# A change to a kernel

A Trainium2 kernel in raw Bass. Each change is traced through the code before it is run; then its result is given, and at the end why.

## The inputs

From the reference program:

~~~python
D_MODEL = 1024
BATCH = 1
SEQ = 512
DEPTH = 1
GRID_W = 64
CTX_LEN = 256
D_MIX = D_MODEL
RET_HEADS = 4
RET_WIDTH = D_MIX // 2
RET_DK = RET_WIDTH // RET_HEADS
RET_DV = RET_WIDTH // RET_HEADS
GLA_HEADS = 4
GLA_WIDTH = D_MIX - RET_WIDTH
GLA_DV = GLA_WIDTH // GLA_HEADS
GLA_DK = GLA_DV // 2
GLA_RANK = 16
GLA_GATE_NORM = 16.0
CHUNK = 64
ROPE_BASE = 10000.0
N_KEYS = 128
N_EXPERTS = N_KEYS * N_KEYS
PEER_HEADS = 8
PEER_TOPK = 16
PEER_DQ = 256
PEER_BLOCK = 128
N_MOD = 6
EPS = 1e-6
IN_SIZES = (RET_WIDTH, RET_WIDTH, RET_WIDTH, RET_WIDTH,
            GLA_HEADS * GLA_DK, GLA_HEADS * GLA_DK, GLA_WIDTH, GLA_WIDTH,
            GLA_RANK, GLA_RANK)
IN_COLS = sum(IN_SIZES)
F32 = jnp.float32
PLE_DIM = 256
D_MIX_2 = D_MODEL
CONV_WIDTH = D_MIX_2 // 2
CONV_HEADS = 8
POOL_WIDTH = D_MIX_2 - CONV_WIDTH
POOL_WINDOWS = (2, 4, 8, 16)
POOL_GROUP = POOL_WIDTH // len(POOL_WINDOWS)
IN_PROJ_WIDTH = 3 * CONV_WIDTH + POOL_WIDTH
CONV_K = 3
PEER_QDIM = 256
def setup_inputs(seed=0):
    out = dict(first_inputs(seed))
    for name, value in second_inputs(seed + 1).items():
        if name != "x":
            out[name + "_2"] = value
    return out
def setup_inputs(seed=0):
    import zlib
    import numpy as np
    out = dict(_drawn_inputs(seed))
    spreads = {}
    factors = {'norm1_w': 2.829,
     'gla_gk_bias_f': 3.721,
     'gla_gk_bias_b': 3.542,
     'g_ple_2': 7.811,
     'norm2_w': 2.708}
    for name, (base, spread) in spreads.items():
        noise = np.random.default_rng([zlib.crc32(name.encode()), seed]).standard_normal(out[name].shape)
        drawn = base * np.exp(spread * noise) if base else spread * noise
        out[name] = __import__('jax').numpy.asarray(drawn.astype(out[name].dtype))
    for name, factor in factors.items():
        out[name] = (out[name] * factor).astype(out[name].dtype)
    return out
~~~

## The kernel

This version passes the check below. Parts that the changes do not touch are left out, as marked.

~~~python
import numpy as np
from contextlib import ExitStack
import concourse.bass as bass
from concourse import mybir
P = 128
F32 = mybir.dt.float32
U32 = mybir.dt.uint32
ALU = mybir.AluOpType
ACT = mybir.ActivationFunctionType
AX_X = mybir.AxisListType.X
D = 1024
KT = D // P
L = 512
TT = L // P
# ... lines 15 to 25 left out
CW = 512
RING = 3
FWD, BWD = 0, 1
PH = 8
TOPK = 16
NKEYS = 128
PQ = PH * 2 * P
SLOTS = 8
IDX_SLOTS = 4
V_CREDIT = 64
N_HEADS = TT * PH
# ... lines 37 to 47 left out
C_IDENT, C_COS, C_SIN = 0, 128, 640
# ... lines 49 to 56 left out
N_CONST = C_GRP + 4
QUADS = P // 32
# ... lines 59 to 91 left out
    before = clock(batch - 1) if batch > 0 else U_LEAD - 1
# ... lines 93 to 132 left out
        self.bank, self.before, self.turn, self.last_in = [], [], 0, {}
    def add(self, name, who, bank=None):
        if bank is None:
            bank, self.turn = self.turn, (self.turn + 1) % 8
        self.bank.append(bank)
        self.before.append(self.last_in.get(bank))
        self.last_in[bank] = len(self.names)
        self.names.append(name)
        self.who.append(who)
        self.total[who] += 1
        self.rank.append(self.total[who])
# ... lines 144 to 147 left out
def plan_jobs():
    jobs = PsumJobs()
    def tile(name, t, banks=(None, None), engines="AD"):
        for half, (who, bank) in enumerate(zip(engines, banks)):
            jobs.add(("nt", name, t, half), who, bank)
# ... lines 153 to 219 left out
    for n in range(2):
        jobs.add(("wo", 0, n), "D")
# ... lines 222 to 224 left out
    jobs.add(("wo", 1, 0), "D")
    tile("n1", 0)
    jobs.add(("wo", 1, 1), "D", 7)
    for t, bank in ((2, 2), (3, 6)):
        for n in range(2):
            jobs.add(("wo", t, n), "D", bank + n)
# ... lines 231 to 240 left out
        jobs.add(("cb", j), "D", 4 + j)
    for g in range(4):
        jobs.add(("py", g), "A", g % 2)
    jobs.add(("wo2", 0, 0), "D", 6)
# ... lines 245 to 254 stand in the diff
    for n in range(2):
        jobs.add(("pyL", n), "A", 2 + n)
    jobs.add(("kT", 1, 3), "A", 6)
    for t, bank in ((1, 6), (2, 2), (3, 6)):
        for n in range(2):
            jobs.add(("wo2", t, n), "D", bank + n)
    for t in (1, 2, 3):
        tile("gf", t, (6, 7), "AA")
# ... lines 263 to 282 left out
def build(nc, a, consts, inv_counts, out):
    jobs = plan_jobs()
    with ExitStack() as ctx:
# ... lines 286 to 291 left out
        ring = sb("ring", [P, RING * KT * CW])
        const = sb("const", [P, N_CONST])
        row_a = sb("row_a", [P, D])
        row_b = sb("row_b", [P, D])
# ... lines 296 to 305 left out
        scr = sb("scr", [P, SCR])
# ... lines 307 to 310 left out
        def at(base, off, *dims):
            n = int(np.prod(dims))
            v = base[:, off:off + n]
            if len(dims) == 1:
                return v
            if len(dims) == 2:
                return v.rearrange("p (a b) -> p a b", b=dims[1])
            return v.rearrange("p (a b c) -> p a b c", b=dims[1], c=dims[2])
# ... lines 319 to 348 left out
        G = at(const, C_COS, L)
        G_mid, G_last, G_neg = at(const, C_AHEAD, L), at(const, C_AHEAD + 512, L), at(const, C_AHEAD + 1024, L)
        kc_exp, kcT = at(const, C_SIN, LC), at(const, C_SIN + LC, TC, P)
# ... lines 352 to 354 left out
        ret_sq = at(row_a, 0, 2, 512)
# ... lines 356 to 358 left out
        mod_rows = at(row_b, 0, 2, CW)[0:2]
        raw_keys = at(scr, 4096, PH, 2, P)
        u_rows = at(scr, 0, SLOTS, D)
        v_rows = [at(ring, D * k if k < SLOTS // 2 else 2 * KT * CW + D * (k - SLOTS // 2), D) for k in range(SLOTS)]
        w_q = at(scr, 8192, KT, PQ)
        v_more = [[at(scr, 0, D), at(scr, D, D), at(const, C_COS, D), at(const, C_AHEAD, D)],
                  [at(scr, D * k, D) for k in range(QUADS)]]
        spread = at(ring, KT * CW, 2, TOPK, 32)
        gate = at(ring, KT * CW + 1024, 2, QUADS, TOPK)
        weight = at(ring, KT * CW + 1152, 2, QUADS * 4, 4)
        idx_x = at(ring, KT * CW + 1280, QUADS * 4, 4)
# ... lines 370 to 373 left out
        kT = at(const, C_AHEAD, 2 * PH, P)
        score = at(const, C_COS, 2, 2, NKEYS)
        score_rest = at(const, C_COS + 512, 2, NKEYS)
        cand = at(const, C_COS + 768, TOPK, TOPK)
# ... lines 378 to 390 left out
        tile_diag = at(scr, o + 384, 3, P)
        key_i = sb("key_i", [P, 2, TOPK], U32)
        pos_i = sb("pos_i", [P, TOPK], U32)
        pos_ab = sb("pos_ab", [P, 2, TOPK], U32)
        idx = sb("idx", [P, IDX_SLOTS, TOPK], U32)
# ... lines 396 to 406 stand in the diff
        win = [at(work, 1170 + 392 * i, 392) for i in range(2)]
        inv_edge = at(const, C_TRI, 2, 4, PAD)
        pool_w = at(const, C_AHEAD + 1536, 4, P)
        w_ple, w_proj = w_q[:, :, 0:D], w_q[:, 0:2, D:2 * D]
        p_rows = w_q[:, 2, D:2 * D].rearrange("p (t d) -> p t d", d=256)
# ... lines 412 to 416 left out
        emptied = {"A": sem("act_emptied"), "D": sem("dve_emptied")}
        ident_in, const_in, vec_in, x_in, ctx_in, lg_in = sem("ident_in"), sem("const_in"), sem("vec_in"), sem("x_in"), sem("ctx_in"), sem("lg_in")
        lr_in, row_a_in, row_b_in = sem("lr_in"), sem("row_a_in"), sem("row_b_in")
# ... lines 420 to 438 left out
        late_step, late_pooled = sem("late_step"), sem("late_pooled")
        w_ple_in, w_taps_in, w_q_2_in = sem("w_ple_in"), sem("w_taps_in"), [sem(f"w_q_2_in{i}") for i in range(4)]
        ple_mul, out_ready = sem("ple_mul"), sem("out_ready")
        u_loaded = [sem(f"u_loaded{i}") for i in range(SLOTS)]
        v_loaded = [sem(f"v_loaded{i}") for i in range(SLOTS + QUADS)]
        u_used = sem("u_used")
        v_used = sem("v_used")
        x_cur_set, xn_ready = sem("x_cur_set"), sem("xn_ready")
# ... lines 447 to 451 left out
        idx_expanded, idx_moved, idx_packed = sem("idx_expanded"), sem("idx_moved"), sem("idx_packed")
        w_moved, w_packed = sem("w_moved"), sem("w_packed")
        x_added = sem("x_added")
        route_step = sem("route_step")
        sum_scaled = sem("sum_scaled")
        def full(eng, *name):
            n = jobs.number(*name)
            eng.wait_ge(bank_ready, n + 1)
            return psum[jobs.bank[n]]
        def empty(eng, *name):
            n = jobs.number(*name)
            eng.wait_ge(emptied[jobs.who[n]], jobs.rank[n])
# ... lines 464 to 466 left out
        def col_of(k):
            return (k % QUADS) * 4 + k // QUADS
# ... lines 469 to 472 left out
        def _(sp):
            wide = {"w_mod": a["w_mod"][0], "w_in": a["w_in"][0], "w_out": a["w_out"][0],
                    "w_o_2": a["w_o_2"][0]}
            def load_chunk(n):
# ... lines 477 to 482 left out
                else:
                    raw = at(ring, (n % RING) * KT * CW, 2 * PH, P)
# ... lines 485 to 496 left out
            sp.dma_start(lg[:, 0, 0:4], a["ret_decay_f"][0].partition_broadcast(P)).then_inc(lg_in, 16)
            sp.dma_start(lg[:, 0, 4:8], a["ret_decay_b"][0].partition_broadcast(P)).then_inc(lg_in, 16)
            load_chunk(3)
            sp.dma_start(const[:, P:], consts[:, P:]).then_inc(const_in, 16)
# ... lines 501 to 514 left out
            sp.dma_start(row_a[:, :], a["b_mod"][0, 2 * D:3 * D].partition_broadcast(P)).then_inc(row_a_in, 16)
            sp.dma_start(row_b[:, :], a["b_mod"][0, 5 * D:6 * D].partition_broadcast(P)).then_inc(row_b_in, 16)
# ... lines 517 to 524 left out
            all_empty(sp, "wo", TT - 1, 1)
            sp.dma_start(row_a[:, :], a["norm_f_w"].partition_broadcast(P)).then_inc(row_a_in, 16)
            sp.wait_ge(q_done, N_HEADS - PH // 2)
# ... lines 528 to 534 left out
            for i, edge in enumerate((slice(0, PAD), slice(L - PAD, L))):
                sp.dma_start(inv_edge[:, i, :, :], inv_counts[:, edge].partition_broadcast(P)).then_inc(inv_in, 16)
            sp.dma_start(pool_w, a["pool_w_2"][0].rearrange("g c d -> c g d")).then_inc(pool_w_in, 16)
            for col, batch in ((0, N_BATCH - 3), (CW, N_BATCH - 2)):
                sp.wait_ge(v_used, QUADS * (batch + 1) + V_CREDIT)
# ... lines 540 to 551 stand in the diff
            sp.dma_start(p_rows, a["p_2"][0, 0].rearrange("(t p) d -> p t d", p=P)).then_inc(p_in, 16)
            sp.dma_start(w_proj, a["w_ple_proj_2"][0].rearrange("(k p) n -> p k n", p=P)).then_inc(w_proj_in, 16)
            for t in range(TT):
                sp.wait_ge(out_ready, t + 1)
                sp.dma_start(out[0, t * P:(t + 1) * P, :], X[:, t, :]).then_inc(out_done, 16)
            sp.wait_ge(out_done, 16 * TT)
        @block.gpsimd
        def _(pool):
# ... lines 560 to 581 left out
            def gathers(layer, table_u, table_v, last_projection, beside={}):
                n0 = layer * N_HEADS
                up_rows = v_rows + v_more[layer]
                def u_gather(j, k):
                    n = n0 + j
# ... lines 587 to 589 left out
                    nc.gpsimd.indirect_dma_start(u_rows[:, k % SLOTS, :], None, table_u,
                                                 bass.IndirectOffsetOnAxis(idx[:, n % IDX_SLOTS, k:k + 1], 0)
                                                 ).then_inc(u_loaded[k % SLOTS], 16)
                def v_gather(j, k):
                    n = n0 + j
                    if k == 0:
                        pool.wait_ge(idx_packed, n + 1)
                    batch = (j * TOPK + k) // QUADS
                    slot = QUADS * v_set(batch) + k % QUADS
                    if batch != WIDE_FROM:
                        pool.wait_ge(v_used, n0 * TOPK + QUADS * v_last(batch) + k % QUADS + 1 + V_CREDIT)
                    nc.gpsimd.indirect_dma_start(up_rows[slot], None, table_v,
# ... lines 602 to 607 stand in the diff
                    if b == WIDE_FROM:
                        pool.wait_ge(u_used, (layer + 1) * N_ROWS + SLOTS)
                        pool.wait_ge(s_done, (layer + 1) * N_HEADS)
                        pool.wait_ge(routed, (layer + 1) * N_HEADS + 2)
                    for i in range(QUADS * b, QUADS * b + QUADS):
# ... lines 613 to 616 left out
                        beside[b]()
            def zero_pads():
                nc.gpsimd.memset(z_pad[:, 0:1], 0.0).then_inc(pads_zeroed, 1)
                for i in range(2):
                    nc.gpsimd.memset(u_pad[i][:, 0:PAD], 0.0).then_inc(pads_zeroed, 1)
# ... lines 622 to 629 stand in the diff
            state_pe = {"job": 0}
            def begin(*name):
                n = state_pe["job"]
                assert jobs.names[n] == name, (jobs.names[n], name)
                state_pe["job"] += 1
# ... lines 635 to 643 left out
            def tile_rows(name, t):
                i = DIAGS.index((name, t))
                pe.wait_ge(t_diag, i + 1)
                for half in range(2):
                    o = begin("nt", name, t, half)
                    for k in range(4):
                        c0 = (4 * half + k) * P
                        last = mm(o[:, k * P:(k + 1) * P], X[:, t, c0:c0 + P], tile_diag[:, i % 3, :], 0, 1)
                    last.then_inc(bank_ready, 1)
# ... lines 653 to 863 left out
            def peer(layer, start, beside):
                n0 = layer * N_HEADS
                up_rows = v_rows + v_more[layer]
                def scores_q(j):
                    n, h = n0 + j, j % PH
                    if h == 0:
                        pe.wait_ge(x_cur_set, n // PH + 1)
# ... lines 871 to 891 left out
                def block_rows():
                    for k in range(KT):
                        last = nc.tensor.transpose(psum[k // 4][:, (k % 4) * P:(k % 4 + 1) * P], x_cur[:, k, :], ident)
                    last.then_inc(xn_ready, 1)
# ... lines 896 to 899 left out
                def move_idx(j):
                    n = n0 + j
                    pe.wait_ge(idx_expanded, n + 1)
                    if j >= 2:
                        pe.wait_ge(w_packed, n - 1)
                    to_quads(psum[4 + n % 2], 0, idx_x).then_inc(idx_moved, 1)
                def move_weights(j):
                    n = n0 + j
                    pe.wait_ge(weighted, n + 1)
                    pe.wait_ge(s_copied, min(n + 3, n0 + N_HEADS))
                    pe.wait_ge(idx_packed, n + 1)
                    to_quads(psum[4 + n % 2], 2 * P, weight[:, n % 2, :, :]).then_inc(w_moved, 1)
                def add_up(batch):
                    n, h, b = n0 + batch // QUADS, batch // QUADS % PH, batch % QUADS
                    if h == 0 and b == 0:
                        pe.wait_ge(x_added, n // PH + 1)
                    pe.wait_ge(spread_set, n * TOPK + QUADS * (b + 1))
                    slot = QUADS * v_set(batch)
                    for g in range(QUADS):
                        pe.wait_ge(v_loaded[slot + g], 16 * v_round(layer, batch))
# ... lines 920 to 929 left out
                for batch in range(N_BATCH):
                    for m in heads_at(batch, 0):
                        if m % PH == 0 and m > 0:
                            pe.wait_ge(u_used, (n0 + m) * TOPK + SLOTS)
# ... lines 934 to 948 left out
            def start_first(scores, block_rows, move_idx):
# ... lines 950 to 959 left out
                block_rows()
                scores(1)
                project("wo", 1, w, (1,))
                move_idx(0)
                project("wo", 2, w)
                move_idx(1)
                scores(2)
                project("wo", 3, w)
                for half in range(2):
                    empty(pe, "wo", 2, half)
# ... lines 970 to 976 left out
            def first_cols():
                pe.wait_ge(w_taps_in, 16)
                for t in range(TT - 1):
                    for half in range(2):
                        empty(pe, "nt", "gm", t, half)
# ... lines 982 to 987 left out
            def early_pool(g):
# ... lines 989 to 991 left out
                pe.wait_ge(u_used, N_ROWS + SLOTS)
                mm(o[:, 0:EARLY], pool_w[:, g, :], mix[:, 4 + g, 0:EARLY], 0, 1).then_inc(bank_ready, 1)
            beside = {0: lambda: tile_rows("n1", 1), 2: lambda: tile_rows("n1", 2), 4: lambda: tile_rows("n1", 3),
                      94: lambda: tile_rows("gm", 0), 95: lambda: tile_rows("gm", 1), 100: lambda: tile_rows("gm", 2),
# ... lines 996 to 1004 left out
            def late_cols(name, c0):
                o = begin(name)
                for j in range(4):
                    last = mix_products(o[:, j * P:(j + 1) * P], c0 + j * P, slice(L - P, L))
                last.then_inc(bank_ready, 1)
            def start_second(scores, block_rows, move_idx):
# ... lines 1011 to 1014 left out
                    empty(pe, "py", j)
                project("wo2", 0, w, (0,))
                tile_rows("gm", TT - 1)
                use_chunk("w_o_2", CW)
# ... lines 1019 to 1041 stand in the diff
                    for g in (2 * n, 2 * n + 1):
                        last = mm(o[:, (g % 2) * LATE:(g % 2 + 1) * LATE], pool_w[:, g, :], mix[:, 4 + g, EARLY:L], 0, 1)
# ... lines 1044 to 1051 stand in the diff
                    empty(pe, "pyL", n)
                project("wo2", 2, w)
                move_idx(1)
                scores(2)
                project("wo2", 3, w)
                for half in range(2):
                    empty(pe, "wo2", 2, half)
# ... lines 1059 to 1064 left out
            def gate(t, n):
                if n == 0:
                    pe.wait_ge(w_ple_in, 16)
                    empty(pe, "nt", "gp", t, 0)
                    empty(pe, "nt", "gp", t, 1)
# ... lines 1070 to 1084 left out
            def third_rows():
                pe.wait_ge(u_used, 2 * N_ROWS + SLOTS)
                tile_rows("gp", 2)
            beside = {0: lambda: tile_rows("gf", 1), 2: lambda: tile_rows("gf", 2), 4: lambda: tile_rows("gf", 3),
                      94: lambda: tile_rows("gp", 0), 95: lambda: tile_rows("gp", 1), 96: lambda: p_cols(0), 97: lambda: p_cols(1),
# ... lines 1090 to 1093 left out
            tile_rows("gp", TT - 1)
# ... lines 1095 to 1098 left out
        def _(act):
            def copy_out(dst, *name, scale=1.0):
                o = full(act, *name)
                n = int(np.prod(dst.shape[1:]))
                src = o[0:dst.shape[0], 0:n]
                if len(dst.shape) == 3:
                    src = src.rearrange("p (a b) -> p a b", b=dst.shape[2])
                return nc.scalar.activation(dst, src, ACT.Copy, scale=scale)
# ... lines 1107 to 1118 left out
            def tile_out(name, t, gains, shifts):
                for half in range(2):
                    if jobs.who[jobs.number("nt", name, t, half)] == "A":
                        o = full(act, "nt", name, t, half)
                        for j in range(4):
                            k = 4 * half + j
                            ins = nc.scalar.activation(hT[:, k, t * P:(t + 1) * P], o[:, j * P:(j + 1) * P], ACT.Identity,
                                                       bias=shifts(k), scale=gains(k))
                        ins.then_inc(emptied["A"], 1)
# ... lines 1128 to 1165 left out
            for h in range(HEADS):
                copy_out(rkT[:, h, :], "rk", h, scale=RET_DK ** -0.5).then_inc(emptied["A"], 1)
            for h in range(HEADS):
                copy_out(rqT[:, h, :], "rq", h).then_inc(emptied["A"], 1)
            for g in range(2):
                copy_out(rkTc[:, 2 * g:2 * g + 2, :], "rkc", g, scale=RET_DK ** -0.5).then_inc(emptied["A"], 1)
            for t in range(TT):
                copy_out(rv[:, t, :], "rv", t).then_inc(emptied["A"], 1)
            for t in range(TC):
                copy_out(rvc[:, t, :], "rvc", t).then_inc(emptied["A"], 1)
            for h in range(HEADS):
                copy_out(o_ret[:, :, h * DV:(h + 1) * DV], "ro", h).then_inc(emptied["A"], 1)
# ... lines 1178 to 1184 left out
            for p in range(PAIRS):
                copy_out(gqT[:, p, :], "gq", p, scale=GLA_DK ** -0.5).then_inc(emptied["A"], 1)
# ... lines 1187 to 1194 left out
            for p in range(PAIRS):
                copy_out(gkT[:, p, :], "gk", p).then_inc(emptied["A"], 1)
            copy_out(gkTc, "gkc").then_inc(emptied["A"], 1)
            act.wait_ge(head_step, 2 * TT + 1)
            nc.scalar.activation(hstat[:, 2, 0:TT * HEADS], hstat[:, 1, 0:TT * HEADS], ACT.Sqrt).then_inc(head_root, 1)
            for t in range(0, TT, 2):
                copy_out(gv[:, t, :], "gv", t).then_inc(emptied["A"], 1)
            copy_out(gvc[:, 0, :], "gvc", 0).then_inc(emptied["A"], 1)
            for p in range(PAIRS):
                for d in (FWD, BWD):
# ... lines 1205 to 1215 left out
                    copy_out(ret_gate[:, i, :], "rg", i).then_inc(emptied["A"], 1)
                    copy_out(kcT, "kcT", p, d).then_inc(emptied["A"], 1)
                    copy_out(kdT[:, i, :, :], "kdT", p, d).then_inc(emptied["A"], 1)
            for h in range(HEADS):
                for d in (FWD, BWD):
                    copy_out(g_p[2 * h + d], "gs", h, d).then_inc(emptied["A"], 1)
# ... lines 1222 to 1234 left out
            for k in range(0, KT, 2):
                copy_out(yT[:, k, :], "yT", k).then_inc(emptied["A"], 1)
            def peer(layer, projection, rows, gelu_func, start, beside):
                n0 = layer * N_HEADS
                def rows_of(t):
                    nc.scalar.activation(x_cur, hT[:, :, t * P:(t + 1) * P], ACT.Copy).then_inc(x_cur_set, 1)
                def softmax_exp(j):
                    act.wait_ge(topped, n0 + j + 1)
                    nc.scalar.activation(exp_s, top2, ACT.Exp, bias=neg_max, accum_out=exp_sum).then_inc(exp_done, 1)
                def gelu_of(j):
                    n = n0 + j
                    act.wait_ge(u_used, n * TOPK + (TOPK + SLOTS))
# ... lines 1247 to 1287 left out
                for batch in range(N_BATCH):
# ... lines 1289 to 1292 left out
                    for j in heads_at(batch, SLOTS - 2 * TOPK + 4):
                        s_out(j)
                        if j % PH == PH - 1 and j + 1 < N_HEADS:
                            rows_of((j + 1) // PH)
                    if batch % QUADS == 3 and batch + 1 < N_BATCH:
                        spread_out((batch + 1) // QUADS)
                    if batch in beside:
                        beside[batch]()
            def start_first(rows_of, scores_out, softmax_exp):
                added("wo", 0)
                tile_square("n1", 0)
                tile_root("n1", 0)
                for g in range(4):
                    copy_out(kT[:, 4 * g:4 * g + 4, :], "kT", 0, g).then_inc(emptied["A"], 1)
                tile_out("n1", 0, in_gain, in_shift)
                empty(act, "nt", "n1", 0, 0)
                empty(act, "nt", "n1", 0, 1)
# ... lines 1310 to 1312 left out
                softmax_exp(0)
                softmax_exp(1)
                scores_out(2)
                added("wo", 1)
                tile_square("n1", 1)
                tile_root("n1", 1)
            no_shift = lambda k: 0.0
# ... lines 1320 to 1326 left out
            def gate_cols(j):
                if j >= 2:
                    empty(act, "cv", j - 2)
                copy_out(c_gate[:, j % 2, :], "cc", j).then_inc(emptied["A"], 1)
            def pool_cols(g):
# ... lines 1332 to 1335 left out
                copy_out(u_pad[g % 2][:, PAD:PAD + L - P], "pu", g).then_inc(emptied["A"], 1)
            def pool_rows(g):
                copy_out(yT[:, 4 + g, 0:EARLY], "py", g, scale=col("pool_scale_2", g)).then_inc(emptied["A"], 1)
            in_gain, in_shift = (lambda k: gain[:, 2, k:k + 1]), (lambda k: mod[:, 3 * KT + k, 0:1])
            act_after = {0: lambda: tile_out("n1", 1, in_gain, in_shift), 2: lambda: tile_out("n1", 2, in_gain, in_shift),
                         4: lambda: tile_out("n1", 3, in_gain, in_shift), 93: lambda: mid_squares("nf", (0, 1), (x_added, 3)), 94: lambda: mid_squares("gm", (0, 1), (x_new, 2)),
                         95: lambda: tile_out("gm", 0, mix_gain, no_shift), 96: lambda: tile_out("gm", 1, mix_gain, no_shift),
                         98: lambda: mid_squares("nf", (2,), (x_added, 4)), 99: lambda: mid_squares("gm", (2,), (x_new, 3)),
                         101: lambda: tile_out("gm", 2, mix_gain, no_shift)}
# ... lines 1345 to 1349 left out
            peer(0, "wo", "n1", ACT.Gelu, start_first, act_after)
            pool_rows(3)
            def start_second(rows_of, scores_out, softmax_exp):
                mid_squares("nf", (3,), (x_added, 1 + TT))
                mid_squares("gm", (3,), (x_new, TT))
                tile_out("gm", 3, mix_gain, no_shift)
                added("wo2", 0)
# ... lines 1357 to 1370 stand in the diff
                        last = nc.scalar.activation(yT[:, 4 + g, EARLY:L], o[:, (g % 2) * LATE:(g % 2 + 1) * LATE], ACT.Copy,
# ... lines 1372 to 1378 stand in the diff
                tile_square("gf", 1)
                tile_root("gf", 1)
                scores_out(2)
            ple_gain = lambda k: col("g_ple_2", k)
            def gates(t):
# ... lines 1384 to 1390 left out
            def p_out(k):
                copy_out(pT[:, k, :], "pT", k).then_inc(emptied["A"], 1)
            ffn_gain = lambda k: col("g_ffn_2", k)
            act_after = {0: lambda: tile_out("gf", 1, ffn_gain, no_shift), 2: lambda: tile_out("gf", 2, ffn_gain, no_shift),
                         4: lambda: tile_out("gf", 3, ffn_gain, no_shift), 93: lambda: mid_squares("gp", (0, 1), (x_added, TT + 3)),
                         95: lambda: tile_out("gp", 0, ple_gain, no_shift), 96: lambda: tile_out("gp", 1, ple_gain, no_shift),
                         97: lambda: p_out(0), 98: lambda: p_out(1), 99: lambda: mid_squares("gp", (2,), (x_added, TT + 4)),
                         100: lambda: gates(0), 102: lambda: tile_out("gp", 2, ple_gain, no_shift), 103: lambda: gated(0),
                         106: lambda: gates(1), 108: lambda: gated(1), 112: lambda: gates(2), 114: lambda: gated(2)}
            peer(1, "wo2", "gf", ACT.Gelu_apprx_tanh, start_second, act_after)
            mid_squares("gp", (3,), (x_added, 1 + 2 * TT))
            tile_out("gp", 3, ple_gain, no_shift)
# ... lines 1403 to 1405 left out
        def _(dve):
            V = nc.vector
            dve.sem_inc(u_used, SLOTS)
            dve.sem_inc(routed, 2)
            dve.sem_inc(x_added, 1)
# ... lines 1411 to 1421 left out
            def tile_rstd(name, t):
# ... lines 1423 to 1426 left out
                if (name, t) in DIAGS:
                    i = DIAGS.index((name, t))
                    if i >= 3:
                        full(dve, "nt", *DIAGS[i - 3], 1)
# ... lines 1431 to 1434 left out
            def tile_out(name, t, gains, shifts):
                o = full(dve, "nt", name, t, 1)
                for k in range(4):
                    dst, src = hT[:, 4 + k, t * P:(t + 1) * P], o[:, k * P:(k + 1) * P]
                    if shifts is None:
                        ins = V.tensor_scalar(dst, src, gains(4 + k), None, ALU.mult)
                    else:
                        ins = V.tensor_scalar(dst, src, gains(4 + k), shifts(4 + k), ALU.mult, ALU.add)
                ins.then_inc(emptied["D"], 1)
# ... lines 1444 to 1451 left out
                V.tensor_copy(mod_rows[:, c % 2, :], o[0:2, :]).then_inc(emptied["D"], 1)
# ... lines 1453 to 1464 left out
            V.tensor_copy(cols[:, :], o[:, 0:N_VEC]).then_inc(emptied["D"], 1)
# ... lines 1466 to 1500 left out
                    V.tensor_tensor(tmp, o[:, :], sin_t, ALU.mult).then_inc(emptied["D"], 1)
# ... lines 1502 to 1505 left out
            def masks(h):
# ... lines 1507 to 1511 left out
                V.tensor_tensor(m[:, 0, 384:512], m[:, 0, 384:512], const[:, C_TWICE:C_TWICE + P], ALU.mult).then_inc(mask_step, 1)
# ... lines 1513 to 1529 left out
                    V.tensor_tensor(r_p[:, j, :], o[:, :], m, ALU.mult).then_inc(emptied["D"], 1)
# ... lines 1531 to 1538 left out
                V.tensor_tensor(r, o[:, :], r, ALU.add).then_inc(emptied["D"], 1)
# ... lines 1540 to 1561 left out
                V.tensor_scalar(la[:, t, :], o[:, :], 0.0, 1.0 / GATE_NORM, ALU.min, ALU.mult).then_inc(emptied["D"], 1)
# ... lines 1563 to 1573 left out
                V.tensor_copy(gv[:, t, :], o[:, :]).then_inc(emptied["D"], 1)
            head_roots(0)
            o = full(dve, "gvc", 1)
            V.tensor_copy(gvc[:, 1, :], o[:, :]).then_inc(emptied["D"], 1)
# ... lines 1578 to 1587 left out
                    V.tensor_copy(G, o[:, :]).then_inc(emptied["D"], 1)
# ... lines 1589 to 1603 left out
                    V.tensor_copy(state[64:128, i, c, :], o[64:128, DV:2 * DV]).then_inc(emptied["D"], 1)
# ... lines 1605 to 1636 left out
                V.tensor_copy(yT[:, k, :], o[:, :]).then_inc(emptied["D"], 1)
            empty(dve, "g1", 1)
            dve.wait_ge(gains_done, 3)
            def add_projection(layer, name, t, halves=(0, 1)):
                for n in halves:
                    o, x = full(dve, name, t, n), X[:, t, n * CW:(n + 1) * CW]
                    if layer == 0:
                        V.tensor_tensor(o[:, :], o[:, :], row_a[:, n * CW:(n + 1) * CW], ALU.mult).then_inc(wo_mul, 1)
                        dve.wait_ge(wo_mul, 2 * t + n + 1)
                    V.tensor_tensor(x, o[:, :], x, ALU.add).then_inc(emptied["D"], 1)
            def peer(layer, projection, rows, start):
                n0 = layer * N_HEADS
                def route(j):
                    n, h = n0 + j, j % PH
                    step = [0]
                    def then(ins):
                        step[0] += 1
                        ins.then_inc(route_step, 1)
                    def after(k):
                        dve.wait_ge(route_step, k)
                    dve.wait_ge(s_copied, n + 1)
                    dve.sem_clear(route_step)
                    s = score[:, h % 2, :, :]
                    for half in range(2):
                        then(V.max(top1[:, half, 0:8], s[:, half, :]))
                    for half in range(2):
                        after(1 + half)
                        then(V.match_replace(score_rest[:, half, :], top1[:, half, 0:8], s[:, half, :], LOWEST))
                    for half in range(2):
                        then(V.max_index(key_i[:, half, 0:8], top1[:, half, 0:8], s[:, half, :]))
                    for half in range(2):
                        after(3 + half)
                        then(V.max(top1[:, half, 8:16], score_rest[:, half, :]))
                    after(8)
                    then(V.tensor_tensor(cand, top1[:, 0, :].unsqueeze(2).to_broadcast([P, TOPK, TOPK]),
                                         top1[:, 1, :].unsqueeze(1).to_broadcast([P, TOPK, TOPK]), ALU.add))
                    for half in range(2):
                        then(V.max_index(key_i[:, half, 8:16], top1[:, half, 8:16], score_rest[:, half, :]))
                    after(9)
                    flat = cand.rearrange("p a b -> p (a b)")
                    then(V.max(top2[:, 0:8], flat))
                    after(11)
                    then(V.tensor_copy(key_f.rearrange("p a b -> p (a b)"), key_i[:, :, :].rearrange("p a b -> p (a b)")))
                    after(12)
                    then(V.match_replace(cand_rest, top2[:, 0:8], flat, LOWEST))
                    then(V.max_index(pos_i[:, 0:8], top2[:, 0:8], flat))
                    after(14)
                    then(V.max(top2[:, 8:16], cand_rest))
                    then(V.tensor_scalar(neg_max, top2[:, 0:1], -1.0, None, ALU.mult))
                    after(17)
                    V.max_index(pos_i[:, 8:16], top2[:, 8:16], cand_rest).then_inc(topped, 1)
                def route_keys(j):
                    n, h = n0 + j, j % PH
                    step = [17]
                    def then(ins):
                        step[0] += 1
                        ins.then_inc(route_step, 1)
                    def after(k):
                        dve.wait_ge(route_step, k)
                    dve.wait_ge(topped, n + 1)
                    then(V.tensor_scalar(pos_ab[:, 0, :], pos_i[:, :], 4, None, ALU.logical_shift_right))
                    then(V.tensor_scalar(pos_ab[:, 1, :], pos_i[:, :], TOPK - 1, None, ALU.bitwise_and))
                    after(19)
                    hot = onehot.rearrange("p h k a -> p (h k) a")
                    then(V.tensor_tensor(hot, pos_ab[:, :, :].rearrange("p h k -> p (h k)").unsqueeze(2).to_broadcast([P, 2 * TOPK, TOPK]),
                                         const[:, C_IOTA:C_IOTA + TOPK].unsqueeze(1).to_broadcast([P, 2 * TOPK, TOPK]), ALU.is_equal))
                    after(20)
                    then(V.tensor_tensor(onehot, onehot, key_f.unsqueeze(2).to_broadcast([P, 2, TOPK, TOPK]), ALU.mult))
                    after(21)
                    then(V.tensor_reduce(picked.rearrange("p h k -> p (h k)"), hot, AX_X, ALU.add))
                    after(22)
                    then(V.scalar_tensor_tensor(idx_f, picked[:, 0, :], float(NKEYS), picked[:, 1, :], ALU.mult, ALU.add))
                    after(23)
                    V.tensor_copy(idx[:, h % IDX_SLOTS, :], idx_f).then_inc(routed, 1)
                    V.tensor_tensor(idx_x.rearrange("p (g q) s -> p g (q s)", g=QUADS),
                                    idx_f.unsqueeze(1).to_broadcast([P, QUADS, TOPK]), in_group, ALU.mult
                                    ).then_inc(idx_expanded, 1)
                def softmax(j):
                    n = n0 + j
# ... lines 1716 to 1718 left out
                    V.scalar_tensor_tensor(gate[:, n % 2, :, :], exp_s.unsqueeze(1).to_broadcast([P, QUADS, TOPK]), exp_inv,
                                           in_group, ALU.mult, ALU.mult).then_inc(route_step, 1)
                    dve.wait_ge(route_step, 25)
                def pack_idx(j):
                    n = n0 + j
                    dve.wait_ge(idx_moved, n + 1)
                    if n >= V_HEADS:
                        dve.wait_ge(v_used, (n + 1 - V_HEADS) * TOPK + V_CREDIT)
                    V.tensor_copy(idx_v[:, n % V_HEADS, :], psum[4 + n % 2][:, 0:TOPK]).then_inc(idx_packed, 1)
                def dot_products(j, ranks):
                    n = n0 + j
                    for k in ranks:
                        dve.wait_ge(u_loaded[k % SLOTS], n * (16 * TOPK // SLOTS) + 16 * (k // SLOTS + 1))
                        V.tensor_tensor_reduce(u_rows[:, k % SLOTS, :], u_rows[:, k % SLOTS, :], xn, 1.0, 0.0, ALU.mult,
                                               ALU.add, dots[:, n % 2, k:k + 1]).then_inc(u_used, 1)
                def weights(j):
                    n = n0 + j
                    dve.wait_ge(gelu_done, n + 1)
                    V.tensor_tensor(weight[:, n % 2, :, :].rearrange("p (g q) s -> p g (q s)", g=QUADS),
                                    gelu[:, n % 2, :].unsqueeze(1).to_broadcast([P, QUADS, TOPK]), gate[:, n % 2, :, :],
                                    ALU.mult).then_inc(weighted, 1)
                def dots_of(j, ranks):
                    for k in ranks:
                        dot_products(j, (k,))
                        for t in range(TT - 2):
                            if TOPK * j + k + 1 == u_issued(32 * (t + 1)) + 2:
                                add_output(layer, t)
                def head(j):
                    more = j + 1 < N_HEADS
                    if more:
                        route(j + 1)
                    weights(j - 1)
                    if j % PH == 0:
                        dve.wait_ge(xn_ready, (n0 + j) // PH + 1)
                    dots_of(j, range(QUADS))
                    if more:
                        route_keys(j + 1)
                    dots_of(j, range(QUADS, SLOTS))
                    if more:
                        softmax(j + 1)
# ... lines 1759 to 1771 stand in the diff
                    add_projection(layer, projection, 2)
                    weights(0)
                    route(2)
                    dot_products(1, range(QUADS))
                    route_keys(2)
                    add_projection(layer, projection, 3)
                    dot_products(1, range(QUADS, SLOTS))
                    tile_stats(rows, 2)
                    softmax(2)
                    dot_products(1, range(SLOTS, TOPK))
                    tile_stats(rows, 3)
                    pack_idx(2)
                start(route, route_keys, softmax, pack_idx)
                open_heads()
# ... lines 1786 to 1788 left out
            def add_output(layer, t):
                it = layer * TT + t
                dve.wait_ge(v_used, it * (PH * TOPK) + (PH * TOPK + V_CREDIT))
                if layer == 0:
                    V.tensor_tensor(peer_sum, peer_sum, row_b[:, :], ALU.mult).then_inc(sum_scaled, 1)
                    dve.wait_ge(sum_scaled, it + 1)
                V.tensor_tensor(X[:, t, :], peer_sum, X[:, t, :], ALU.add).then_inc(x_added, 1)
            def start_first(route, route_keys, softmax, pack_idx):
                gains, shifts = (lambda k: gain[:, 2, k:k + 1]), (lambda k: mod[:, 3 * KT + k, 0:1])
                add_projection(0, "wo", 0)
                tile_stats("n1", 0)
                gate_row("g2", 1, row_b, row_b_in)
                add_projection(0, "wo", 1, (0,))
                tile_out("n1", 0, gains, shifts)
                route(0)
                route_keys(0)
                softmax(0)
                pack_idx(0)
            mix_gain = lambda k: col("g_mix_2", k)
            def mid_final(tiles):
# ... lines 1809 to 1811 left out
                for t in tiles:
                    tile_final("nf", t, row_a[:, :], x_new)
# ... lines 1814 to 1818 left out
            peer(0, "wo", "n1", start_first)
            mid_final((0, 1))
            mid_stats("gm", (0, 1))
            tile_out("gm", 0, mix_gain, None)
            tile_out("gm", 1, mix_gain, None)
# ... lines 1824 to 1826 left out
            tile_out("gm", 2, mix_gain, None)
# ... lines 1828 to 1835 left out
                V.tensor_tensor(z[:, 1:1 + L - P], o[:, 0:L - P], c_gate[:, j % 2, :], ALU.mult).then_inc(emptied["D"], 1)
# ... lines 1837 to 1845 left out
            for g, w in enumerate(WINDOWS):
                empty(dve, "pu", g)
                V.tensor_copy(u_late[:, g, 0:16], u_pad[g % 2][:, EARLY:EARLY + 16]).then_inc(late_step, 1)
# ... lines 1849 to 1867 left out
                V.tensor_tensor(yT[:, j, 0:EARLY], o[:, 0:EARLY], mix[:, j, 0:EARLY], ALU.mult).then_inc(emptied["D"], 1)
# ... lines 1869 to 1871 left out
            def late_conv():
                empty(dve, "ccL")
                o = full(dve, "cvL")
                V.tensor_tensor(z_late[:, :, 9:9 + P], o.rearrange("p (j t) -> p j t", t=P), c_late, ALU.mult
                                ).then_inc(emptied["D"], 1)
                empty(dve, "cvL")
# ... lines 1878 to 1885 left out
            def late_pool():
                empty(dve, "puL")
                src, n = u_late, 152
                for level in range(4):
                    n -= 1 << level
                    src = src[:, (1 if level else 0):, :]
                    V.tensor_tensor(win_late[level], src[:, :, 0:n], src[:, :, 1 << level:n + (1 << level)], ALU.add
                                    ).then_inc(late_step, 1)
                    dve.wait_ge(late_step, 9 + level)
                    src = win_late[level]
                for g, w in enumerate(WINDOWS):
                    s0 = PAD - w // 2
                    V.tensor_tensor(mix[:, 4 + g, L - PAD:L], win_late[g][:, 0, s0 + P:s0 + LATE], inv_edge[:, 1, g, :],
                                    ALU.mult).then_inc(late_step, 1)
                    V.scalar_tensor_tensor(mix[:, 4 + g, EARLY:L - PAD], win_late[g][:, 0, s0:s0 + P], 1.0 / w,
                                           u_late[:, g, PAD:PAD + P], ALU.mult, ALU.subtract).then_inc(late_step, 1)
                dve.wait_ge(late_step, 20)
                V.tensor_tensor(mix[:, 4:8, L - PAD:L], mix[:, 4:8, L - PAD:L], u_late[:, :, PAD + P:PAD + LATE], ALU.subtract
                                ).then_inc(late_pooled, 1)
            def late_gate():
                full(dve, "cbL", 1)
                dve.wait_ge(conv_step, 24)
                for n in range(2):
                    o = full(dve, "cbL", n)
                    V.tensor_tensor(yT[:, 2 * n:2 * n + 2, EARLY:L], o[:, 0:2 * LATE].rearrange("p (j t) -> p j t", t=LATE),
                                    mix[:, 2 * n:2 * n + 2, EARLY:L], ALU.mult).then_inc(emptied["D"], 1)
            def start_second(route, route_keys, softmax, pack_idx):
                gains = lambda k: col("g_ffn_2", k)
                add_projection(1, "wo2", 0, (0,))
# ... lines 1915 to 1928 stand in the diff
                    empty(dve, "gate", t, n)
                    o, x = full(dve, "pp", t, n), X[:, t, n * CW:(n + 1) * CW]
                    V.tensor_tensor(o[:, :], o[:, :], ple_gate[:, t, n, :], ALU.mult).then_inc(ple_mul, 1)
                    dve.wait_ge(ple_mul, 2 * t + n + 1)
                    V.tensor_tensor(x, o[:, :], x, ALU.add).then_inc(emptied["D"], 1)
            def final(t):
                tile_mean("fin", t)
                tile_final("fin", t, row_b[:, :], out_ready)
            peer(1, "wo2", "gf", start_second)
            mid_stats("gp", (0, 1))
            tile_out("gp", 0, ple_gain, None)
            tile_out("gp", 1, ple_gain, None)
            add_output(1, 2)
            mid_stats("gp", (2,))
            dve.wait_ge(row_b_in, 32)
            add_gated(0)
            final(0)
            tile_out("gp", 2, ple_gain, None)
# ... lines 1947 to 1951 left out
            tile_out("gp", 3, ple_gain, None)
            add_gated(3)
            final(3)
_INPUTS = ["x", "c", "ctx", "c_ctx", "w_mod", "b_mod", "norm1_w", "norm2_w", "w_in", "ret_decay_f", "ret_decay_b",
# ... lines 1956 to 1958 left out
           "g_final_2"]
# ... lines 1960 to 1970 left out
~~~

## The check

Each version is built for the chip and then run in the instruction-level simulator with its race detector on. The run must end, and the outputs must be finite and agree with the reference within bounds. A version can fail by a data race, a semaphore race, a deadlock, NaN or inf, wrong values, a read of memory that it has not written, or a refusal by the build. The simulator fills memory that was never written with NaN and refuses most reads of bytes that still belong to an earlier tile.

## Change 1, to the kernel above

~~~diff
--- before.py
+++ after.py
@@ -245,10 +245,10 @@
     tile("gm", TT - 1, (0, 1))
     jobs.add(("wo2", 0, 1), "D", 7)
     jobs.add(("ccL",), "A", 4)
-    jobs.add(("cvL",), "D", 5)
+    tile("gf", 0, (0, 1))
     for g in range(3):
         jobs.add(("kT", 1, g), "A", 6 + g % 2)
-    tile("gf", 0, (0, 1))
+    jobs.add(("cvL",), "D", 5)
     jobs.add(("puL",), "A", 7)
     for n in range(2):
         jobs.add(("cbL", n), "D", 6 + n)
@@ -396,11 +396,10 @@
         idx_v = sb("idx_v", [P, V_HEADS, TOPK], U32)
         mix = at(scr, 4096, KT, L)
         w_in_2 = w_q
-        late_area = at(scr, 0, 2 * D)
         c_gate = at(scr, 2048, 2, L - P)
         z_late, u_late = at(scr, 2816, 4, 138), at(scr, 3368, 4, 152)
-        win_late = [at(late_area, 0, 4, 151), at(late_area, 604, 3, 149), at(late_area, 1051, 2, 145), at(late_area, 1341, 1, 137)]
-        c_late = at(late_area, 1478, 4, P)
+        win_late = [at(row_a, 0, 4, 151), at(row_b, 0, 3, 149), at(row_a, 604, 2, 145), at(row_b, 447, 1, 137)]
+        c_late = at(const, C_COS, 4, P)
         work = at(ring, KT * CW + 2048, 2048)
         z_pad = at(work, 0, 386)
         u_pad = [at(work, 386 + 392 * i, 392) for i in range(2)]
@@ -540,12 +539,12 @@
                 load_chunk(chunk_number("w_o_2", col))
             sp.wait_ge(v_used, N_ROWS + V_CREDIT)
             load_chunk(chunk_number("keys_2"))
-            sp.wait_ge(x_added, 1 + TT)
-            sp.dma_start(row_b[:, :], a["g_final_2"].partition_broadcast(P)).then_inc(row_b_in, 16)
             w_q_2_rows = a["w_q_2"][0].rearrange("(k p) n -> p k n", p=P)
             for i, last in enumerate((("ccL",), ("cvL",), ("puL",), ("cbL", 1))):
                 full(sp, *last)
                 sp.dma_start(w_q[:, :, i * CW:(i + 1) * CW], w_q_2_rows[:, :, i * CW:(i + 1) * CW]).then_inc(w_q_2_in[i], 16)
+            sp.wait_ge(late_pooled, 1)
+            sp.dma_start(row_b[:, :], a["g_final_2"].partition_broadcast(P)).then_inc(row_b_in, 16)
             sp.wait_ge(q_done, 2 * TT * PH - PH // 2)
             sp.dma_start(w_ple, a["w_ple_gate_2"][0].rearrange("(k p) n -> p k n", p=P)).then_inc(w_ple_in, 16)
             sp.wait_ge(q_done, 2 * TT * PH)
@@ -602,6 +601,11 @@
                                                  bass.IndirectOffsetOnAxis(idx_v[:, n % V_HEADS, col_of(k):col_of(k) + 1], 0)
                                                  ).then_inc(v_loaded[slot], 16)
                 for i in range(U_LEAD):
+                    if layer == 1 and i == 2:
+                        pool.wait_ge(late_pooled, 1)
+                    if layer == 1 and i == 4:
+                        empty(pool, "cbL", 1)
+                        full(pool, "pyL", 1)
                     u_gather(i // TOPK, i % TOPK)
                 full(pool, *last_projection)
                 for b in range(N_BATCH):
@@ -622,8 +626,6 @@
                 nc.gpsimd.memset(z_late[:, :, 137:138], 0.0).then_inc(pads_zeroed, 1)
                 nc.gpsimd.memset(u_late[:, :, 144:152], 0.0).then_inc(pads_zeroed, 1)
             gathers(0, a["peer_down"][0], a["peer_up"][0], ("wo", TT - 1, 1), {96: zero_pads})
-            empty(pool, "cbL", 1)
-            full(pool, "pyL", 1)
             gathers(1, a["expert_u_2"][0], a["expert_v_2"][0], ("wo2", TT - 1, 1))
         @block.tensor
         def _(pe):
@@ -1019,23 +1021,23 @@
                 project("wo2", 0, w, (1,))
                 all_empty(pe, "nt", "gm", TT - 1, 1)
                 late_cols("ccL", 0)
-                late_cols("cvL", CW)
+                tile_rows("gf", 0)
                 use_chunk("keys_2", 0)
                 raw = at(ring, (chunk_number("keys_2") % RING) * KT * CW, 2 * PH, P)
                 keys(1, raw, range(3))
-                tile_rows("gf", 0)
-                late_cols("puL", 2 * CW)
+                late_cols("cvL", CW)
                 pe.wait_ge(x_cur_set, TT + 1)
                 empty(pe, "ccL")
                 scores(0)
+                late_cols("puL", 2 * CW)
+                empty(pe, "nt", "gf", 0, 0)
+                empty(pe, "nt", "gf", 0, 1)
+                block_rows()
                 for n in range(2):
                     o = begin("cbL", n)
                     for j in range(2):
                         last = mix_products(o[:, j * LATE:(j + 1) * LATE], 3 * CW + (2 * n + j) * P, slice(EARLY, L))
                     last.then_inc(bank_ready, 1)
-                empty(pe, "nt", "gf", 0, 0)
-                empty(pe, "nt", "gf", 0, 1)
-                block_rows()
                 pe.wait_ge(late_pooled, 1)
                 for n in range(2):
                     o = begin("pyL", n)
@@ -1044,8 +1046,8 @@
                     last.then_inc(bank_ready, 1)
                 keys(1, raw, (3,))
                 empty(pe, "cvL")
+                move_idx(0)
                 scores(1)
-                move_idx(0)
                 project("wo2", 1, w)
                 for n in range(2):
                     empty(pe, "cbL", n)
@@ -1357,14 +1359,16 @@
                 tile_square("gf", 0)
                 tile_root("gf", 0)
                 copy_out(c_late, "ccL").then_inc(emptied["A"], 1)
+                tile_out("gf", 0, ffn_gain, no_shift)
                 for g in range(3):
                     copy_out(kT[:, 4 * g:4 * g + 4, :], "kT", 1, g).then_inc(emptied["A"], 1)
-                tile_out("gf", 0, ffn_gain, no_shift)
-                copy_out(u_late[:, :, 16:16 + P], "puL").then_inc(emptied["A"], 1)
                 empty(act, "nt", "gf", 0, 0)
                 empty(act, "nt", "gf", 0, 1)
                 rows_of(0)
+                empty(act, "cvL")
                 scores_out(0)
+                copy_out(u_late[:, :, 16:16 + P], "puL").then_inc(emptied["A"], 1)
+                softmax_exp(0)
                 for n in range(2):
                     o = full(act, "pyL", n)
                     for g in (2 * n, 2 * n + 1):
@@ -1372,7 +1376,6 @@
                                                     scale=col("pool_scale_2", g))
                     last.then_inc(emptied["A"], 1)
                 copy_out(kT[:, 12:16, :], "kT", 1, 3).then_inc(emptied["A"], 1)
-                softmax_exp(0)
                 scores_out(1)
                 softmax_exp(1)
                 added("wo2", 1)
@@ -1759,13 +1762,24 @@
                     dots_of(j, range(SLOTS, TOPK))
                     if more:
                         pack_idx(j + 1)
-                def open_heads():
+                def first_dots():
                     route(1)
                     route_keys(1)
-                    dve.wait_ge(xn_ready, n0 // PH + 1)
+                    dve.wait_ge(xn_ready, 1)
                     dot_products(0, range(SLOTS))
-                    add_projection(layer, projection, 1, (1,) if layer == 0 else (0, 1))
+                    add_projection(0, "wo", 1, (1,))
                     dot_products(0, range(SLOTS, TOPK))
+                def second_dots():
+                    dve.wait_ge(xn_ready, TT + 1)
+                    dot_products(0, range(QUADS))
+                    route(1)
+                    dot_products(0, range(QUADS, SLOTS))
+                    pack_idx(0)
+                    route_keys(1)
+                    dot_products(0, range(SLOTS, TOPK))
+                    add_projection(1, "wo2", 1)
+                def open_heads():
+                    (first_dots, second_dots)[layer]()
                     tile_stats(rows, 1)
                     softmax(1)
                     pack_idx(1)
@@ -1915,14 +1929,13 @@
                 tile_out("gm", 3, mix_gain, None)
                 add_projection(1, "wo2", 0, (1,))
                 tile_stats("gf", 0)
+                tile_out("gf", 0, gains, None)
                 late_conv()
-                tile_out("gf", 0, gains, None)
-                late_pool()
-                late_gate()
                 route(0)
                 route_keys(0)
+                late_pool()
                 softmax(0)
-                pack_idx(0)
+                late_gate()
             ple_gain = lambda k: col("g_ple_2", k)
             def add_gated(t):
                 for n in range(2):
~~~

### Trace

1. Diff in order.
- Jobs: `tile("gf", 0, (0, 1))` moves ahead of the kT jobs, and cvL (bank 5) moves behind them.
- Buffers: `win_late` goes to row_a/row_b and `c_late` to const at C_COS.
- SP: the second row_b load moves behind `late_pooled`.
- Pool: the cbL/pyL waits move inside the gather loop at i == 4, with `late_pooled` at i == 2.
- PE: gf 0 is earlier, cvL is after the keys, puL is after scores(0), block_rows is before cbL, and `move_idx(0)` is before `scores(1)`.
- ACT: gf 0 out is earlier, puL is after scores_out(0), `softmax_exp(0)` is before pyL, and `empty(act, "cvL")` is new.
- DVE: gf 0 out precedes late_conv, route(0) precedes late_pool, late_gate comes last, and `pack_idx(0)` moves into second_dots.

2. Job order against the engines. The list reads wo2 0 1, ccL, gf 0 (two halves), kT 0-2, cvL, puL, cbL 0-1, pyL 0-1, kT 3. PE issues wo2, ccL, tile_rows gf, keys range(3), cvL, puL, cbL, pyL, keys (3,), which matches, so the assert in begin holds. ACT ranks: ccL, gf half 0, kT 0-2, puL, pyL 0-1, kT 3; ACT's program has that order. DVE ranks: wo2 0 1, gf half 1, cvL, cbL 0-1, wo2 1; DVE runs add_projection, tile_out, late_conv, late_gate, later add_projection 1. No emptied count is misread.

3. Extents of the new areas. win_late[0] is 4*151 = 604 at row_a 0. win_late[2] is 2*145 = 290 at 604, ending at 894. win_late[1] is 3*149 = 447 at row_b 0. win_late[3] is 137 at 447, ending at 584. All are below 1024 and disjoint. Both inputs of each add start at partition 0 in SBUF, so the operands are legal.

4. Is row_a still live as norm_f_w? Its reader is `tile_final("nf", t, row_a[:, :], x_new)` on DVE. Tile 3's x_new feeds ACT's gm 3 square, which DVE waits for before start_second, so the overwrite is ordered after that read. Row_b's layer 0 reader is the `peer_sum` multiply, also on DVE and earlier. Layer 1's add_projection skips row_a. Where ACT puts its squares is left out.

5. Does g_final_2 land on win_late? SP now has `sp.wait_ge(late_pooled, 1)` before it. The late_pooled instruction follows every win_late read, after `dve.wait_ge(late_step, 20)`. The consumer still waits for row_b_in 32, and the load remains the second one, so 16 + 16 = 32.

6. c_late is C_COS, 512 floats, exactly `score` (2*2*128). Could scores_out(0) overwrite it before late_conv reads it? ACT has `empty(act, "cvL")` first, and that count rises on the very multiply that reads c_late. scores_out(1) follows in ACT's queue. route(0) writes score_rest at C_COS + 512 and cand at + 768, outside it. On the other side, layer 0's wide row at C_COS is read by PE before v_used, x_added, x_new and gm 3, and ccL is issued only after `all_empty(pe, "nt", "gm", TT - 1, 1)`. The overlay is ordered at both ends.

7. Early gathers. Slots 0 and 1 are scr 0..2047, where late_area no longer exists. Layer 0's wide rows there were consumed before route_keys(0) of layer 1, whose `routed` yields the indices; u_gather's own wait is in left-out lines. Slots 2 and 3 are scr 2048..4095: c_gate, z_late (2816..3368), u_late (3368..3976). Readers are the early and late conv and late_pool, all at or before the late_pooled instruction on DVE, with i == 2 gated on it. Slots 4-7 are mix (4096..8191). Its last readers are late_gate and the pyL matmuls, and i == 4 has `empty(pool, "cbL", 1)` and `full(pool, "pyL", 1)`.

8. Deadlock trace.
- PE ccL; ACT has done square/root of gf 0; DVE tile_stats sets t_diag; PE gf 0; ACT and DVE empty it; keys range(3) with ACT copies; cvL.
- DVE late_conv needs ccL emptied and cvL full: both come. ACT rows_of(0) gives x_cur_set TT + 1, and then cvL is empty.
- PE scores(0), ACT scores_out(0), DVE route(0) and route_keys(0). PE puL, ACT copy, ACT softmax_exp(0) on `topped`, already set. DVE late_pool, then softmax(0) on exp_done.
- PE block_rows and cbL (bank 7 freed by the puL copy); late_pooled lets pyL go. DVE late_gate; bank 6 frees for kT 3. PE move_idx(0) finds idx_expanded set, then scores(1).
- DVE second_dots: four dots need gathers 0-3, of which 2 and 3 stand behind late_pooled and none behind the cbL/pyL waits. Dots 4-7 need cbL emptied and pyL full. pack_idx(0) needs idx_moved, already issued. No cycle appears.

9. Does scores(0) need a w_q_2 part that SP loads only after puL, which PE now issues later? Four loads follow ccL, cvL, puL, cbL 1. Head 0's 256 columns lie in part 0, loaded after ccL. The wait inside scores_q is left out; the four-way semaphore fits a wait per part, and part 0 is available.

10. idx_x has one buffer. route_keys(1) overwrites it, while move_idx(0) reads it. second_dots calls `pack_idx(0)`, with its idx_moved wait, before `route_keys(1)`. That closes it. Bank 4: scores(2) follows move_idx(1), which waits idx_expanded of head 1, behind pack_idx(0) on DVE. The bank is not written under the read.

11. Raw keys share ring space with gate and idx_x if keys_2 sits in slot 1. Gate (1024..1151) and idx_x (1280..1343) fall in groups 0-2, which PE reads before scores(0) and hence before s_copied. Group 3 starts at 1536, above both. The homes of dots, gelu and exp_s are left out.

12. hT tile 0 is overwritten before cvL, puL and cbL are issued. Those read `slice(L - P, L)` and `slice(EARLY, L)`, both well above column 128. block_rows still waits for both gf 0 halves before writing banks 0 and 1, and DVE's dots wait `xn_ready` TT + 1 = 5, equal to n0 // PH + 1. Layer 0 waits 1, as before.

13. route_step: route(1) clears it after softmax(0) ended with `dve.wait_ge(route_step, 25)`. late_pool and late_gate use other semaphores, and late_step's absolute counts keep their order.

14. Weighing. No printed line leaves an access unordered or a wait unmet. The riskiest new access is c_late on top of score, closed by `empty(act, "cvL")`; next are the slot 2 and 3 gathers over z_late and u_late, closed by late_pooled. Residual doubt lies in hidden scratch placements and the scores_q wait. The forecast is a pass.

Verdict before the run: it passes the check (chance of passing: 82 in 100).

### Result

The version passed the check. It also gave the right result on a Trainium2 chip.

## Why change 1 passed

A near version failed with a data race:

~~~text
RaceCondition: Single-core race (core 0)
WRITE(ring) without proper synchronization with prior op READ(ring) which is PE instruction #3152, but this WRITE is only synchronized with PE instructions through #3151.
Prior Instruction I-13003 :  PE Matmult wait:S[idx_expanded]>=33 out=[dt.float32@banks_set+2048:[[4096, 32], [1, 16]]] in=[dt.float32@ring_set+5376:[[12288, 128], [4, 16]], dt.float32@const_set+4112:[[4148, 128], [1, 32]]] start_tensor_calc=True stop_tensor_calc=True tile_size=(128, 32) tile_position=(0, 0) 
[cut]
~~~

From that version to this one:

~~~diff
--- before.py
+++ after.py
@@ -1047,6 +1047,6 @@
                 keys(1, raw, (3,))
                 empty(pe, "cvL")
+                move_idx(0)
                 scores(1)
-                move_idx(0)
                 project("wo2", 1, w)
                 for n in range(2):
@@ -1775,6 +1775,6 @@
                     route(1)
                     dot_products(0, range(QUADS, SLOTS))
+                    pack_idx(0)
                     route_keys(1)
-                    pack_idx(0)
                     dot_products(0, range(SLOTS, TOPK))
                     add_projection(1, "wo2", 1)
~~~

The place that could most easily break is the single `idx_x`. DVE's `route_keys(1)` overwrites it, while PE's `move_idx(0)` reads it. In this version `pack_idx(0)` stands before `route_keys(1)`, and its `dve.wait_ge(idx_moved, n + 1)` needs count 33, which the last matmul of `move_idx(0)` gives.

The near version's message ties to these lines. The read at `ring_set+5376` is KT * CW + 1280 = 4096 + 1280, the start of `idx_x`. The wait `idx_expanded` >= 33 is n + 1 for n = 32, head 0 of layer 1, and bank offset 2048 is bank 4. The unnamed write is likely `route_keys(1)`'s `V.tensor_tensor(idx_x...)`. In the near version PE ran `scores(1)` before `move_idx(0)`, and DVE's last tie to PE was `s_copied` for head 1. Instruction #3151 is then likely the last score matmul, and #3152 the first of `move_idx(0)`.

By the code, either moved line orders the pair: `pack_idx(0)` directly, and `move_idx(0)` ahead of `scores(1)` through `s_copied`, since the Trainium skill states that matmuls complete in program order. Each alone is not run. The deciding rule, that a reader must have finished before its bytes are rewritten, comes from the message.

The trace in hindsight. The forecast was right. Step 10 decided it: it named the single buffer and the `idx_moved` wait ahead of `route_keys(1)`. It left out the second protection, PE's `move_idx(0)` before `scores(1)`.

Recounted: `idx_x` spans 1280 to 1343, TT + 1 = 5 equals 32 // 8 + 1, and `route_step` ends at 25.

Step 4 (where ACT puts its squares), step 7 (`u_gather`'s own wait), step 9 (the wait in `scores_q`) and step 11 (the ring slot of keys_2, the homes of dots, gelu and exp_s) rested on left-out lines. The simulator pass settles these doubts for the checker. On the chip only the right result of the reported run is known.

To carry over. When a reordering lets the next head's routing start earlier, check each single-buffered scratch such as `idx_x`: the rewriting engine must already hold a wait that covers the previous head's read on the other engine, not merely a wait on that engine's earlier instruction.
